# A change to a kernel

A Trainium2 kernel in raw Bass. Each change is traced through the code before it is run; then its result is given, and at the end why.

## The inputs

From the reference program:

~~~python
D_MODEL = 1024
BATCH = 1
SEQ = 512
DEPTH = 1
NSA_HEADS = 16
NSA_KV_GROUPS = 2
NSA_HEADS_PER_GROUP = NSA_HEADS // NSA_KV_GROUPS
NSA_HEAD_DIM = 64
CMP_BLOCK = 32
CMP_STRIDE = 16
CMP_HIDDEN = 256
SLC_BLOCK = 64
SLC_TOPN = 16
WINDOW = 512
Q_BLOCK = 128
ROPE_THETA = 500000.0
ROPE_DIM = NSA_HEAD_DIM // 4
FORCED_SCORE = 1.0e4
RET_HEADS = 8
RET_KEY_DIM = 64
RET_VAL_DIM = 128
RET_CHUNK = 128
RET_ROPE_THETA = 10000.0
D_FF = 2816
EPS = 1e-6
GN_EPS = 1e-5
NEG_INF = -1e30
NSA_Q_W = NSA_HEADS * NSA_HEAD_DIM
NSA_KV_W = NSA_KV_GROUPS * NSA_HEAD_DIM
NSA_GATE_W = 3 * NSA_HEADS
RET_QK_W = RET_HEADS * RET_KEY_DIM
RET_V_W = RET_HEADS * RET_VAL_DIM
IN_WIDTHS = (NSA_Q_W, NSA_KV_W, NSA_KV_W, NSA_KV_W, NSA_KV_W, NSA_KV_W, NSA_KV_W,
             NSA_GATE_W, RET_QK_W, RET_QK_W, RET_V_W, RET_V_W, 2 * D_MODEL)
D_IN = sum(IN_WIDTHS)
CHUNK = 64
SB_HEADS = 8
SB_HEAD_DIM = 64
SB_WIDTH = SB_HEADS * SB_HEAD_DIM
DA_HEADS = 4
DA_HEAD_DIM = 64
N_SUB = 3
NEG = -1e30
def setup_inputs(seed=0):
    out = dict(first_inputs(seed))
    for name, value in second_inputs(seed + 1).items():
        if name != "x":
            out[name + "_2"] = value
    return out
def setup_inputs(seed=0):
    import zlib
    import numpy as np
    out = dict(_drawn_inputs(seed))
    spreads = {}
    factors = {'ffn1_norm': 5.087,
     'mix_norm': 3.817,
     'cmp_pos_emb': 15.469,
     'ret_gn_gain': 22.806,
     'ffn2_norm': 19.424,
     'final_norm': 7.937,
     'b_ada_2': 3.785,
     'da_lambda_q1_2': 64.0,
     'da_lambda_k1_2': 64.0,
     'da_subln_2': 19.064,
     'norm_pre_2': 4.032,
     'norm_post_2': 4.082,
     'da_lambda_q2_2': 8.0,
     'da_lambda_k2_2': 7.623}
    for name, (base, spread) in spreads.items():
        noise = np.random.default_rng([zlib.crc32(name.encode()), seed]).standard_normal(out[name].shape)
        drawn = base * np.exp(spread * noise) if base else spread * noise
        out[name] = __import__('jax').numpy.asarray(drawn.astype(out[name].dtype))
    for name, factor in factors.items():
        out[name] = (out[name] * factor).astype(out[name].dtype)
    return out
~~~

## The kernel

This version passes the check below. Parts that the changes do not touch are left out, as marked.

~~~python
import math
from contextlib import ExitStack
import numpy as np
import concourse.bass as bass
from concourse import mybir
F32 = mybir.dt.float32
F32R = mybir.dt.float32r
BF16 = mybir.dt.bfloat16
ALU = mybir.AluOpType
ACT = mybir.ActivationFunctionType
AX = mybir.AxisListType
P = 128
T = 512
TB = T // P
D = 1024
KD = D // P
# ... lines 17 to 19 left out
GN_EPS = 1e-5
DH = 64
SCALE = DH ** -0.5
N_CMP = (T - 32) // 16 + 1
UNIT = 1024
RING = 4
LOOKAHEAD = 3
# ... lines 27 to 33 left out
ADA_HALF = ADA_N // 2
ADA_STAGES = ("a.ffn2", "b.ffn1")
DOWN_TILES = (8, 8, KF - 16)
VG_W = 2 * P + 48
# ... lines 38 to 43 stand in the diff
        ("a.ffn1.up", *ffn_up), ("a.ffn1.down", *ffn_down),
        ("a.in.fm", [UNIT] * 4, 5), ("a.in.vg", [2 * VG_W] * 4, 1), ("a.in.vr", [UNIT] * 4, 2),
# ... lines 46 to 49 left out
        ("b.in.fm", [UNIT] * 4, 4), ("b.in.tm", [UNIT] * 4, 2),
# ... lines 51 to 53 left out
    out, unit, off = {}, 0, 0
# ... lines 55 to 63 left out
    def sem(self, name):
        if name not in self.sems:
            self.sems[name] = self.stack.enter_context(self.nc.semaphore(name))
        return self.sems[name]
    def to(self, name, *event, by=1):
        self.count[name] = self.count.get(name, 0) + by
        assert (name, event) not in self.made, (name, event)
        self.made[name, event] = self.count[name]
        return by
    def at(self, name, *event):
        if self.known is None:
            return 1
        return self.known[name, event]
class Kernel:
    def __init__(self, nc, dram, out, known, stack):
        self.nc, self.dram, self.out, self.stack = nc, dram, out, stack
        self.plan, self.n_units, _ = stream_plan()
        self.signals = Signals(nc, stack, known)
        self.sem, self.to, self.at = self.signals.sem, self.signals.to, self.signals.at
        self.met = {}
        self.place_tiles()
    def place(self, offset, *specs):
        got = []
        for name, shape, dtype in specs:
            got.append(self.nc.alloc_sbuf_tensor_at(name, list(shape), dtype, offset=offset))
            offset += int(np.prod(shape[1:])) * (2 if dtype == BF16 else 4)
            offset = (offset + 31) // 32 * 32
        assert offset <= self.nc.sbuf_usable_end, (specs[0][0], offset)
        return got, offset
    def place_tiles(self):
        nc, place = self.nc, self.place
# ... lines 95 to 105 left out
        (self.sq, self.ssq, self.tmp), region = place(
            squares, ("sq", [P, 2, T], F32), ("ssq", [P, T], F32), ("tmp", [P, 4, T], F32))
        (self.y1,), _ = place(start + KD * T * 4, ("y_over_hs", [P, KD, T], F32))
        (self.a_s,), behind = place(region, ("ffn_act", [P, 2, KF, T], F32R))
        (self.masks,), _ = place(behind, ("masks", [P, 2, P], F32))
        (ada_w,), _ = place(behind, ("ada_w", [P, 2, ADA_CHUNK], F32))
        self.ada_w, self.ada_acc = (ada_w[:, 0, :], ada_w[:, 1, :], self.sq[:, 1, :]), (self.rs_in, self.ssq)
        self.ps = self.stack.enter_context(nc.psum_tensor("ps", [P, 8, T], F32))
        self.vec = lambda j: self.vecs[:, j, :]
        self.h_parts = (self.hs[:, 0], self.hs[:, 1])
        self.lam = self.rs_in[:, 0:384].rearrange("p (a n) -> p a n", n=64)
        self.rs, self.eps, self.col_in = self.sq[:, 0, :], self.tiny[:, 14:15], self.coef[:, 6, 0:4]
        (pqr, self.vg, self.gates, self.vr), _ = place(
            region, ("pqr", [P, 20, T], F32), ("vg", [P, TB, 5, DH + 1], F32), ("gates", [P, TB, 54], F32),
            ("vr", [P, TB, D], F32))
# ... lines 121 to 130 stand in the diff
            ("perm_n", [P, P], F32), ("cmp_cos", [P, 32], F32), ("cmp_sin", [P, 32], F32),
            ("cmp_bias", [P, 8, 32], F32), ("cmp_mask", [P, 8, 32], F32))
        (self.kc_raw, self.kc, self.vc, self.pc, self.pct), behind = place(
            after_vg, ("kc_raw", [P, N_CMP], F32), ("kc", [P, N_CMP], F32), ("vc", [P, 2, P], F32),
            ("pc", [P, 8, 32], F32), ("pct", [P, 2 * P], F32))
        (self.cx, self.cxs, self.hid, self.hid_rows), end = place(
# ... lines 137 to 145 left out
        (self.scratch_n,), _ = place(region + 8 * T * 4, ("rope_scratch", [P, T], F32))
        self.scratch_cmp = self.tmp[:, 2, :]
        (self.ret_hi, self.ret_lo, self.att_hi, self.att_lo), _ = place(
            region + 12 * T * 4, ("ret_hi", [P, KD, T], F32R), ("ret_lo", [P, KD, T], F32R),
            ("att_hi", [P, KD, T], F32R), ("att_lo", [P, KD, T], F32R))
        (self.mixed_a, self.mix_parts), _ = place(region, ("mixed_a", [P, KD, T], F32), ("mix_parts", [P, 2, KD, T], F32R))
# ... lines 152 to 156 left out
        (self.sb_work, self.sp_hi, self.sp_lo, self.tri), _ = place(
            parts, ("sb_work", [P, 5 * T // 2], F32), ("sp_hi", [P, 5 * T // 2], F32R),
            ("sp_lo", [P, 5 * T // 2], F32R), ("tri", [P, 2, P], F32R))
        (self.v_slot,), _ = place(squares + 2 * 5 * T // 2 * 4, ("v_slot", [P, 2, TB, P], F32))
# ... lines 161 to 163 left out
        (self.pt_d, self.distance, self.slope, self.mean, self.gained), _ = place(
            parts, ("turned_d", [P, 3 * self.PT_AT + T], F32), ("distance", [P, T], F32R), ("slope", [P, 2, P], F32R),
            ("mean", [P, P], F32), ("gained", [P, T], F32))
        self.slopes = self.p2[:, 17, 0:8]
        (self.da_out,), _ = place(region + 8 * T * 4, ("da_out", [P, 2, 4, T], F32R))
        (self.sb_out,), _ = place(region, ("sb_out", [P, 2, 4, T], F32R))
        (self.mixed_b,), _ = place(behind, ("mixed_b", [P, KD, T], F32))
        (self.y2,), _ = place(region, ("y_over_region", [P, KD, T], F32))
    def meet(self, e):
        n = self.met[e.engine] = self.met.get(e.engine, 0) + 1
        e.drain().then_inc(self.sem("met"), 1)
        e.wait_ge(self.sem("met"), 4 * n)
# ... lines 176 to 188 left out
    def act_split(self, g):
# ... lines 190 to 195 left out
        nc.scalar.activation(self.split[:, s, 0, :], self.raw[:, s, :], ACT.Copy).then_inc(self.sem("unit_hi"), 1)
    def pool_split(self, g):
        if g >= self.n_units:
            return
        nc, s = self.nc, g % RING
        nc.gpsimd.wait_ge(self.sem("unit_hi"), g + 1)
        nc.gpsimd.tensor_tensor(self.split[:, s, 1, :], self.raw[:, s, :], self.split[:, s, 0, :].bitcast(F32),
                                ALU.subtract).then_inc(self.sem("unit_lo"), 1)
    def units(self, name):
        ph = self.plan[name]
        per = len(ph["widths"])
        return [(t, u, ph["unit"] + t * per + u) for t in range(ph["n"]) for u in range(per)]
# ... lines 208 to 221 left out
        nc, sem, to, at = self.nc, self.sem, self.to, self.at
        nc.tensor.wait_ge(sem("ssq"), at("ssq", n, KD - 2))
# ... lines 224 to 228 left out
        nc, sem, to, at = self.nc, self.sem, self.to, self.at
# ... lines 230 to 234 left out
        nc, sem, to, at = self.nc, self.sem, self.to, self.at
# ... lines 236 to 244 left out
        nc, sem, to = self.nc, self.sem, self.to
        nc.scalar.activation(out, square, ACT.Sqrt, bias=self.eps, scale=1.0 / D).then_inc(sem("root"), to("root", n))
# ... lines 247 to 253 left out
        nc, sem, to, at = self.nc, self.sem, self.to, self.at
        column = self.tiny[:, 4:8] if column is None else column
        nc.vector.wait_ge(sem("root"), at("root", n))
        nc.vector.reciprocal(column, self.tiny[:, 0:4]).then_inc(sem("rstd"), to("rstd", n))
        nc.vector.wait_ge(sem("rstd"), at("rstd", n))
# ... lines 259 to 263 left out
        nc, sem, to, at = self.nc, self.sem, self.to, self.at
# ... lines 265 to 273 left out
        nc, sem, to = self.nc, self.sem, self.to
# ... lines 275 to 277 left out
        nc, sem, to, at = self.nc, self.sem, self.to, self.at
# ... lines 279 to 283 left out
        nc, sem, to, at = self.nc, self.sem, self.to, self.at
# ... lines 285 to 291 left out
        nc, sem, to, at = self.nc, self.sem, self.to, self.at
# ... lines 293 to 296 left out
    def dve_two_roots(self, n, after):
        nc, sem, to, at = self.nc, self.sem, self.to, self.at
        mean, inverse, both = (self.tiny[:, k:k + 4] for k in (0, 4, 8))
# ... lines 300 to 310 left out
        nc.vector.reciprocal(second, root).then_inc(sem("rstd"), to("rstd", after))
        nc.vector.wait_ge(sem("rstd"), at("rstd", after))
# ... lines 313 to 323 left out
    def dve_normed_to_hs(self, n, gain, rs, shift=None):
        nc, sem, to, at = self.nc, self.sem, self.to, self.at
        def scale(j):
# ... lines 327 to 338 left out
        nc, sem, to, at = self.nc, self.sem, self.to, self.at
# ... lines 340 to 347 left out
        nc, sem, to, at = self.nc, self.sem, self.to, self.at
# ... lines 349 to 354 left out
        nc, sem, to, at = self.nc, self.sem, self.to, self.at
# ... lines 356 to 375 left out
        nc, sem, to, at = self.nc, self.sem, self.to, self.at
# ... lines 377 to 412 left out
        nc, sem, to, at = self.nc, self.sem, self.to, self.at
# ... lines 414 to 451 left out
        nc, sem, to, at = self.nc, self.sem, self.to, self.at
# ... lines 453 to 501 left out
        self.nc.vector.memset(self.ssq[:, :], 0.0).then_inc(self.sem("ssq"), self.to("ssq", n, -1))
# ... lines 503 to 505 left out
        nc, sem, to, at = self.nc, self.sem, self.to, self.at
# ... lines 507 to 509 left out
        nc.vector.wait_ge(sem("ssq"), at("ssq", n, j - 1))
        nc.vector.tensor_tensor(self.ssq[:, :], self.ssq[:, :], self.sq[:, j % 2, :], ALU.add).then_inc(
            sem("ssq"), to("ssq", n, j))
    def act_square(self, n, j, src):
        nc, sem, to, at = self.nc, self.sem, self.to, self.at
        if j >= 2:
            nc.scalar.wait_ge(sem("ssq"), at("ssq", n, j - 2))
        nc.scalar.activation(self.sq[:, j % 2, :], src, ACT.Square).then_inc(sem("squared"), to("squared", n, j))
    def act_square_residual(self, gain=None):
        def residual(stage, j, bank, g):
# ... lines 520 to 523 left out
            if gain is not None:
                if j >= 2:
                    nc.scalar.wait_ge(sem("ssq_gained"), at("ssq_gained", n, j - 2))
                nc.scalar.activation(self.tmp[:, j % 2, :], self.x[:, j, :], ACT.Square,
                                     scale=gain[:, j:j + 1]).then_inc(sem("squared_gained"), to("squared_gained", n, j))
# ... lines 529 to 539 left out
    def dve_add_residual(self, scale, late=None, gained=False):
# ... lines 541 to 562 left out
    def dve_add_normed(self, n, y, post):
        nc, sem, to, at = self.nc, self.sem, self.to, self.at
        self.dve_rstd(post)
        nc.vector.wait_ge(sem("rstd_rows"), at("rstd_rows", post))
        def scale(j):
# ... lines 568 to 578 left out
        nc, sem, to, at = self.nc, self.sem, self.to, self.at
# ... lines 580 to 583 left out
    def pe_fm_tile(self, g, bank, src, k_from=0, k_n=KD, ready=None):
# ... lines 585 to 591 left out
        nc, sem, to, at = self.nc, self.sem, self.to, self.at
# ... lines 593 to 605 left out
    def act_fm_project(self, name, dst, late=False):
        nc, sem, to, at = self.nc, self.sem, self.to, self.at
        for t, u, g in self.units(name):
# ... lines 609 to 612 left out
            if not late and u % 2 == 0:
                nc.scalar.wait_ge(sem("unit_used"), g + 1)
                nc.scalar.activation(dst[:, 4 * t + u, :], self.ps[:, u, :], ACT.Copy).then_inc(
                    sem("fm_act"), to("fm_act", name, t, u))
    def dve_fm_project(self, name, dst, late=False):
        nc, sem, to, at = self.nc, self.sem, self.to, self.at
# ... lines 619 to 621 left out
        for t, u, g in self.units(name):
            if late:
                nc.vector.wait_ge(sem("unit_used"), g + 1)
                nc.vector.tensor_tensor(dst[:, 4 * t + u, :], self.ps[:, u, :], self.rs_in[:, :], ALU.mult).then_inc(
                    sem("fm_dve"), to("fm_dve", name, t, u))
            elif u % 2 == 1:
                nc.vector.wait_ge(sem("unit_used"), g + 1)
                nc.vector.tensor_copy(dst[:, 4 * t + u, :], self.ps[:, u, :]).then_inc(
                    sem("fm_dve"), to("fm_dve", name, t, u))
    TM_BANK = {("a.in.vg", 0): 4, ("a.in.vr", 0): 0, ("a.in.vr", 1): 4, ("b.in.tm", 0): 4, ("b.in.tm", 1): 0}
    def pe_tm_project(self, name, width):
        nc, sem, to, at = self.nc, self.sem, self.to, self.at
        fm = name[0] + ".in.fm"
        for t, u, g in self.units(name):
            bank = self.TM_BANK[name, t]
            if bank == 0 and u == 0:
                last = self.plan[fm]["n"] - 1
                for v in range(4):
                    e = "fm_dve" if fm == "a.in.fm" or v % 2 == 1 else "fm_act"
                    nc.tensor.wait_ge(sem(e), at(e, fm, last, v))
            if name == "a.in.vr" and t == 1 and u == 0:
                nc.tensor.wait_ge(sem("tm_act"), at("tm_act", "a.in.vg", 0, 2))
                nc.tensor.wait_ge(sem("tm_dve"), at("tm_dve", "a.in.vg", 0, 3))
            nc.tensor.wait_ge(sem("unit_lo"), g + 1)
            for kk in range(2):
                j = 2 * u + kk
                for b in range(TB):
                    mm = self.three_passes(self.ps[:, bank + b, 0:width], slice(kk * width, (kk + 1) * width),
# ... lines 650 to 655 stand in the diff
            self.act_split(g + LOOKAHEAD)
            if u == 3:
                nc.scalar.wait_ge(sem("unit_used"), g + 1)
                for b in (0, 2):
                    for dst, src in copies(b, t, self.ps[:, self.TM_BANK[name, t] + b, :]):
                        if name[0] == "a":
                            i = nc.scalar.activation(dst, src, ACT.Copy, scale=self.col_in[:, b:b + 1])
                        else:
                            i = nc.scalar.activation(dst, src, ACT.Copy)
                    i.then_inc(sem("tm_act"), to("tm_act", name, t, b))
# ... lines 666 to 671 stand in the diff
                    for dst, src in copies(b, t, self.ps[:, self.TM_BANK[name, t] + b, :]):
                        if name[0] == "a":
# ... lines 674 to 676 left out
                    i.then_inc(sem("tm_dve"), to("tm_dve", name, t, b))
# ... lines 678 to 684 left out
    def sp_ada(self, chunk, u):
        nc, sem, at = self.nc, self.sem, self.at
        for j in ADA_TILES[u]:
            tile = chunk * KD + j
            if chunk % ADA_HALF == 0 and j < ADA_SLOTS:
                nc.sync.wait_ge(sem("unit_used"), self.plan[ADA_STAGES[chunk // ADA_HALF] + ".up"]["unit"] + 2)
# ... lines 691 to 695 left out
    def sp_ada_stage(self, name):
        units, chunk0 = self.units(name), ADA_HALF * ADA_STAGES.index(name[:-3])
# ... lines 698 to 703 left out
    def dve_ada(self, pre, t, u):
        nc, sem, to, at = self.nc, self.sem, self.to, self.at
        chunk = ADA_HALF * ADA_STAGES.index(pre) + t - 1
        if u == 3 and 1 < t <= ADA_HALF + 1:
            cols = slice((chunk - 1) * TB, chunk * TB)
            nc.vector.wait_ge(sem("ada_summed"), chunk)
            nc.vector.tensor_tensor(self.mod[:, cols], self.ps[:, 4, 0:TB], self.b_ada[:, cols], ALU.add).then_inc(
# ... lines 711 to 724 left out
        nc, sem = self.nc, self.sem
# ... lines 726 to 735 left out
    def pe_rope(self, tag, x, perm, bank, n=T):
        self.nc.tensor.matmul(self.ps[:, bank, 0:n], perm, x, start=True, stop=True).then_inc(
            self.sem("rope_permuted"), self.to("rope_permuted", *tag))
    def pool_rope(self, tag, x, cos, scratch, n=T):
        self.nc.gpsimd.tensor_tensor(scratch[:, 0:n], x, cos, ALU.mult).then_inc(
            self.sem("rope_cos"), self.to("rope_cos", *tag))
    def dve_rope(self, tag, out, sin, bank, scratch, n=T):
        nc, sem, to, at = self.nc, self.sem, self.to, self.at
        nc.vector.wait_ge(sem("rope_permuted"), at("rope_permuted", *tag))
        nc.vector.wait_ge(sem("rope_cos"), at("rope_cos", *tag))
        nc.vector.tensor_tensor(out, self.ps[:, bank, 0:n], sin, ALU.mult).then_inc(
# ... lines 747 to 857 stand in the diff
            if t > 0:
                nc.tensor.wait_ge(sem("gr_scaled"), at("gr_scaled", t - 1, u))
            nc.tensor.wait_ge(sem("unit_lo"), g + 1)
            self.pe_fm_tile(g, u, self.h_parts).then_inc(sem("unit_used"), 1)
    def act_gate_retention(self):
        nc, sem, to, at = self.nc, self.sem, self.to, self.at
        for t, u, g in self.units("a.in.gr"):
            tile, x = t * 4 + u, self.tmp[:, u, :]
# ... lines 866 to 869 left out
            nc.scalar.activation(self.ret_hi[:, tile, :], x, ACT.Copy).then_inc(sem("ret_hi"), to("ret_hi", t, u))
            nc.scalar.activation(self.att_hi[:, tile, :], self.pq[:, tile, :], ACT.Copy).then_inc(
                sem("att_hi"), to("att_hi", t, u))
    def dve_gate_retention(self):
        nc, sem, to, at = self.nc, self.sem, self.to, self.at
        for t, u, g in self.units("a.in.gr"):
# ... lines 876 to 882 left out
            nc.vector.tensor_tensor(x, x, self.pr[:, tile, :], ALU.mult).then_inc(sem("gr_mul"), to("gr_mul", t, u))
            nc.vector.wait_ge(sem("ret_hi"), at("ret_hi", t, u))
            nc.vector.tensor_tensor(self.ret_lo[:, tile, :], x, self.ret_hi[:, tile, :].bitcast(F32),
                                    ALU.subtract).then_inc(sem("ret_lo"), to("ret_lo", t, u))
# ... lines 887 to 892 left out
    def dve_compress(self):
        nc, sem, to, at = self.nc, self.sem, self.to, self.at
        for kv in range(2):
            for g in range(2):
                rows = slice(64 * g, 64 * g + 64)
                for par in range(2):
                    i = nc.vector.tensor_tensor(
                        self.cx[64 * par:64 * par + 64, kv, :, g * N_CMP:(g + 1) * N_CMP],
# ... lines 901 to 906 stand in the diff
        nc.vector.tensor_tensor(flat(self.cxs[:, 1, :, :, :]), flat(self.cx[:, :, :, :]),
                                flat(self.cxs[:, 0, :, :, :]).bitcast(F32), ALU.subtract).then_inc(
# ... lines 909 to 920 left out
    def pool_compress(self):
        self.nc.gpsimd.wait_ge(self.sem("vc"), self.at("vc", "k"))
        self.pool_rope(("cmp",), self.kc_raw[:, :], self.cmp_cos[:, 0:N_CMP], self.scratch_cmp, n=N_CMP)
    def act_compress(self):
        nc, sem, to, at = self.nc, self.sem, self.to, self.at
        flat = lambda a: a.rearrange("p a b c -> p (a b c)")
        nc.scalar.wait_ge(sem("cx"), at("cx"))
        nc.scalar.activation(flat(self.cxs[:, 0, :, :, :]), flat(self.cx[:, :, :, :]), ACT.Copy).then_inc(
            sem("cx_hi"), to("cx_hi"))
# ... lines 930 to 935 stand in the diff
        nc.scalar.wait_ge(sem("hid_turned"), at("hid_turned"))
        nc.scalar.activation(self.hid[:, :, :, :].rearrange("p a b n -> p (a b n)"), self.ps[:, 2, 0:8 * N_CMP],
                             ACT.Copy).then_inc(sem("hid"), to("hid"))
        nc.scalar.activation(self.gates[:, :, :], self.gates[:, :, :], ACT.Sigmoid)
    def pe_compress(self):
        nc, sem, to, at = self.nc, self.sem, self.to, self.at
        nc.tensor.wait_ge(sem("cx_lo"), at("cx_lo"))
        for t, u, g in self.units("a.cmp"):
            kv, part = u // 4, u % 4
            nc.tensor.wait_ge(sem("unit_lo"), g + 1)
            for jj in range(4):
                j = part * 4 + jj
                mm = self.three_passes(self.ps[0:2 * N_CMP, kv, 0:2 * P], slice(jj * 256, (jj + 1) * 256),
# ... lines 949 to 954 stand in the diff
                c = (2 * kv + hf) * 2 * N_CMP
                mm = nc.tensor.transpose(self.ps[:, 2, c:c + 2 * N_CMP], self.hid_rows[:, kv, hf * P:(hf + 1) * P],
                                         self.ident[0:2 * N_CMP, 0:2 * N_CMP])
        mm.then_inc(sem("hid_turned"), to("hid_turned"))
        nc.tensor.wait_ge(sem("hid"), at("hid"))
        for g in range(2):
# ... lines 961 to 963 left out
            for hf in range(2):
                mm = nc.tensor.matmul(self.ps[0:N_CMP, 5 + g, 0:64], self.hid[:, 1, hf, g * N_CMP:(g + 1) * N_CMP],
# ... lines 966 to 971 stand in the diff
        return self.ps[:, first + off // T, off % T:off % T + n]
    def act_split_q(self, e, src, q_parts, z, scale=1.0):
        nc, sem, to = self.nc, self.sem, self.to
        for r in range(2):
            i = nc.scalar.activation(q_parts[64 * r:64 * r + 64, z, r, :], src[64 * r:64 * r + 64, :], ACT.Copy,
                                     scale=scale)
        i.then_inc(sem("q_hi"), to("q_hi", *e))
    def dve_split_q(self, e, src, q_parts, z, scale=1.0):
        nc, sem, to, at = self.nc, self.sem, self.to, self.at
# ... lines 981 to 987 left out
        nc, sem, to = self.nc, self.sem, self.to
# ... lines 989 to 1006 left out
        nc, sem, at = self.nc, self.sem, self.at
# ... lines 1008 to 1026 left out
        nc, sem, to, at = self.nc, self.sem, self.to, self.at
# ... lines 1028 to 1040 left out
        nc, sem, to, at = self.nc, self.sem, self.to, self.at
        bank = self.pe_turn_bank("t", p, i)
        nc.tensor.wait_ge(sem("scaled_n"), at("scaled_n", p, i))
        j = 0
        for kind, b, _ in self.SCORE_BANKS[i]:
# ... lines 1046 to 1052 left out
        bank = self.ps[:, self.turn_bank("t", p, i), :]
        for kind, b, _ in self.SCORE_BANKS[i]:
# ... lines 1055 to 1138 left out
    def dve_cmp_gated(self, t):
        nc, sem, to, at = self.nc, self.sem, self.to, self.at
        pc, small = self.pc[:, :, 0:N_CMP], self.cmp_small
# ... lines 1142 to 1365 left out
    def pe_stick_breaking(self):
# ... lines 1367 to 1374 left out
        def times_v(m):
# ... lines 1376 to 1381 left out
            for kb in range(TB):
                off, n = SPANS[kb]
# ... lines 1384 to 1386 left out
        def sums(m):
            nc.tensor.wait_ge(sem("sp_lo"), at("sp_lo", m, 2))
            for a in SPAN_ORDER:
                self.pe_sb_score(m, a, False)
                for b in range(a, TB):
                    off, n = SPANS[b]
# ... lines 1393 to 1441 left out
    def dve_stick_breaking(self):
        nc, sem, to, at = self.nc, self.sem, self.to, self.at
        def add(m):
# ... lines 1445 to 1899 left out
    def dve_start(self):
# ... lines 1901 to 1904 left out
        nc.vector.memset(self.ps[:, 6, :], 0.0).then_inc(sem("ssq"), to("ssq", n, -1))
# ... lines 1906 to 1910 left out
        for j in range(KD - 1):
            nc.vector.wait_ge(sem("squared"), at("squared", n, j))
            nc.vector.wait_ge(sem("ssq"), at("ssq", n, j - 1))
            total = self.ps[:, 6, :]
            nc.vector.tensor_tensor(self.ssq[:, :] if j == KD - 2 else total, self.sq[:, j % 2, :], total,
                                    ALU.add).then_inc(sem("ssq"), to("ssq", n, j))
        nc.vector.wait_ge(sem("ident_landed"), 16)
    def act_tables(self, *tables):
        for dst, name in tables:
            self.nc.scalar.dma_start(dst, self.dram[name]).then_inc(self.sem("tables"), 16)
    def tables_here(self, e, n):
        e.wait_ge(self.sem("tables"), 16 * n)
    TABLES_A, TABLES_SB = 12, 15
    def dve_setup(self):
# ... lines 1925 to 1932 left out
        nc.vector.tensor_reduce(self.tiny[:, 0:2], self.lam[:, 4:6, :], AX.X, ALU.add).then_inc(
# ... lines 1934 to 1937 left out
    def act_setup(self):
        nc, sem, to, at = self.nc, self.sem, self.to, self.at
        nc.scalar.wait_ge(sem("lam"), at("lam", "sums"))
        nc.scalar.activation(self.tiny[:, 2:4], self.tiny[:, 0:2], ACT.Exp).then_inc(sem("lam"), to("lam", "exp"))
    def shift(self, s):
        return self.mod[:, 3 * s * KD:(3 * s + 1) * KD]
    def dve_modulation(self, *stages):
        nc, sem, to, at = self.nc, self.sem, self.to, self.at
        nc.vector.wait_ge(sem("ada_out"), ADA_N if 2 in stages else ADA_HALF)
        for s in stages:
            _, scale, gate = (self.mod[:, (3 * s + j) * KD:(3 * s + j + 1) * KD] for j in range(3))
# ... lines 1949 to 1956 left out
    def tensor(self):
        nc, sem, at = self.nc, self.sem, self.at
        self.pe_ffn("a.ffn1")
# ... lines 1960 to 1969 stand in the diff
        self.meet(nc.tensor)
        self.pe_gate_retention()
# ... lines 1972 to 2000 left out
    def scalar(self):
# ... lines 2002 to 2005 left out
        self.act_fm_project("a.in.fm", self.pqr, late=True)
        self.act_tables((self.cos_r[:, :], "cos_r"), (self.sin_r[:, :], "sin_r"), (self.perm_r[:, :], "perm_r"),
                        (self.cos_n[:, :], "cos_n"), (self.sin_n[:, :], "sin_n"), (self.perm_n[:, :], "perm_n"),
                        (self.cmp_cos[:, :], "cmp_cos"), (self.cmp_sin[:, :], "cmp_sin"),
# ... lines 2010 to 2021 stand in the diff
        self.meet(nc.scalar)
# ... lines 2023 to 2051 left out
    def vector(self):
# ... lines 2053 to 2056 left out
        self.dve_fm_project("a.in.fm", self.pqr, late=True)
        nc.vector.memset(self.vg[:, :, :, DH:DH + 1], 1.0)
        nc.vector.memset(self.vg[:, :, 4, 0:DH], 0.0)
        nc.vector.memset(self.gates[:, :, :], 0.0).then_inc(sem("cleared"), to("cleared", "vg"))
# ... lines 2061 to 2070 stand in the diff
        self.meet(nc.vector)
        self.dve_gate_retention()
# ... lines 2073 to 2075 left out
        self.dve_ffn("a.ffn2", self.dve_add_residual(0.5, gained=True), hook=self.dve_ada)
# ... lines 2077 to 2102 left out
    def pool_stage(self, name):
        for t, u, g in self.units(name):
            self.pool_split(g + LOOKAHEAD)
    def pool_ffn(self, pre):
        self.pool_stage(pre + ".up")
        self.pool_stage(pre + ".down")
    def gpsimd(self):
        nc, sem, at = self.nc, self.sem, self.at
        tile = self.tmp_at
        for g in range(LOOKAHEAD):
            self.pool_split(g)
# ... lines 2114 to 2124 stand in the diff
        self.pool_nsa()
        self.meet(nc.gpsimd)
        self.pool_stage("a.in.gr")
        self.meet(nc.gpsimd)
        self.pool_merge("a.merge", self.mixed_a)
        self.pool_stage("a.out")
# ... lines 2131 to 2169 left out
def shape_constants():
# ... lines 2171 to 2187 left out
    cc, cs, _ = rope_table(DH // 4, 500000.0, ends)
# ... lines 2189 to 2213 left out
def lay_out(a):
    split = np.cumsum([1024, 128, 128, 128, 128, 128, 128, 48, 512, 512, 1024, 1024, 2048])
    q, kc, vc, ks, vs, kw, vw, ga, qr, kr, vr, gr, gm = np.split(a["w_in"][0], split[:-1], axis=1)
    parts = []
    add = lambda x: parts.append(np.ascontiguousarray(x).reshape(-1))
# ... lines 2219 to 2241 left out
    ret = tiles(a["w_branch_ret"][0].reshape(8, P, D)[heads].reshape(D, D))
# ... lines 2243 to 2258 left out
    vecs = [col(a["ffn1_norm"]), col(a["mix_norm"]), a["ret_gn_gain"][0][heads].T, col(a["ffn2_norm"]),
# ... lines 2260 to 2271 left out
def kernel(**inputs):
# ... lines 2273 to 2278 left out
    for _ in range(2):
        nc = bacc.Bacc("TRN2", target_bir_lowering=False, num_devices=1)
        dram = {n[3:]: nc.dram_tensor(n, v.shape, mybir.dt.from_np(v.dtype), kind="ExternalInput").ap()
# ... lines 2282 to 2289 left out
~~~

## The check

Each version is built for the chip and then run in the instruction-level simulator with its race detector on. The run must end, and the outputs must be finite and agree with the reference within bounds. A version can fail by a data race, a semaphore race, a deadlock, NaN or inf, wrong values, a read of memory that it has not written, or a refusal by the build. The simulator fills memory that was never written with NaN and refuses most reads of bytes that still belong to an earlier tile.

## Change 1, to the kernel above

~~~diff
--- before.py
+++ after.py
@@ -38,6 +38,7 @@
 NEG = -1.0e30
 SPANS = {0: (0, T), 1: (T, T - P), 3: (2 * T - P, P), 2: (2 * T, T - 2 * P)}
 SPAN_ORDER = (0, 1, 3, 2)
+RET_SPANS = (SPANS, {2: (5 * T // 2, T - 2 * P), 0: (3 * T, T), 1: (4 * T, T - P), 3: (5 * T - P, P)})
 def stream_plan():
     ffn_up, ffn_down = ([UNIT] * 4, KF // 2), ([w * P for w in DOWN_TILES] * 4, 2)
     plan = [
@@ -121,10 +122,15 @@
         after_vg = region + 20 * T * 4 + TB * (5 * (DH + 1) + 54) * 4 + 32 & ~31
         after_vr = after_vg + TB * D * 4
         self.pqr, self.pq, self.pr = pqr, pqr[:, 0:12, :], pqr[:, 12:20, :]
-        (self.cos_r, self.sin_r, self.perm_r, self.decay, self.sd, self.bn, self.mv), _ = place(
+        (self.cos_r, self.sin_r, self.perm_r, self.decay, self.sd, self.bn, self.mv, o_ret), ret_end = place(
             after_vr, ("cos_r", [P, T], F32), ("sin_r", [P, T], F32), ("perm_r", [P, P], F32),
-            ("decay", [P, 2, T], F32), ("decayed", [P, TB, T], F32), ("bn", [P, TB, 6], F32), ("mv", [P, 2, TB, 2], F32))
+            ("decay", [P, 2, T], F32), ("decayed", [P, 2, 5 * T // 2], F32), ("bn", [P, TB, 6], F32),
+            ("mv", [P, 2, TB, 2], F32), ("o_ret", [P, TB, P], F32))
+        self.o_ret = (o_ret, self.ssq[:, :].rearrange("p (b n) -> p b n", b=TB))
+        self.ret_roped = ((self.tmp[:, 0, :], self.tmp[:, 1, :]), (self.tmp[:, 2, :], self.tmp[:, 3, :]))
+        self.ret_cos = (self.sq[:, 0, :], self.sq[:, 1, :])
         tables = nc.sbuf_usable_end - 8064 & ~31
+        assert ret_end <= tables
         (self.pos, self.w2, self.cos_n, self.sin_n, self.perm_n, self.cmp_cos, self.cmp_sin, self.cmp_bias,
          self.cmp_mask), _ = place(
             tables, ("pos", [P, 2, 16], F32), ("w2", [P, 2, 2, 64], F32), ("cos_n", [P, T], F32), ("sin_n", [P, T], F32),
@@ -650,6 +656,8 @@
                                            self.hs[:, 0, j, b * P:(b + 1) * P], self.hs[:, 1, j, b * P:(b + 1) * P],
                                            g % RING, j == 0, j == KD - 1, weight_moves=True)
             mm.then_inc(sem("unit_used"), 1)
+            if (name, t, u) == ("a.in.vr", 1, 1):
+                self.pe_ret_first_rope()
     def act_tm_project(self, name, copies):
         nc, sem, to, at = self.nc, self.sem, self.to, self.at
         for t, u, g in self.units(name):
@@ -666,6 +674,10 @@
     def dve_tm_project(self, name, copies):
         nc, sem, to, at = self.nc, self.sem, self.to, self.at
         for t, u, g in self.units(name):
+            if (name, t, u) == ("a.in.vr", 1, 3):
+                self.tables_here(nc.vector, self.TABLES_A)
+                for z in range(2):
+                    self.dve_ret_rope(0, z, z)
             if u == 3:
                 nc.vector.wait_ge(sem("unit_used"), g + 1)
                 for b in (1, 3):
@@ -747,111 +759,166 @@
             sem("rope_sin"), to("rope_sin", *tag))
         nc.vector.wait_ge(sem("rope_sin"), at("rope_sin", *tag))
         nc.vector.tensor_tensor(out, out, scratch[:, 0:n], ALU.add).then_inc(sem("roped"), to("roped", *tag))
-    def ret_slots(self):
-        o = [s.rearrange("p (b n) -> p b n", b=TB) for s in (self.tmp[:, 3, :], self.sq[:, 0, :])]
-        return (self.tmp[:, 0, :], self.tmp[:, 1, :]), (self.tmp[:, 2, :], self.sq[:, 1, :]), o
+    def ret_span(self, h, kb):
+        off, n = RET_SPANS[h % 2][kb]
+        return self.ps[:, off // T, off % T:off % T + n]
+    def ret_decayed(self, h, kb):
+        off, n = RET_SPANS[h % 2][kb]
+        off -= 5 * T // 2 * (h % 2)
+        return self.sd[:, h % 2, off:off + n]
+    def pe_ret_rope(self, i, z, bank=7):
+        self.pe_rope(("ret", i, z), self.pr[:, i + 4 * z, :], self.perm_r[:, :], bank)
+    def pe_ret_first_rope(self):
+        nc, sem, at = self.nc, self.sem, self.at
+        self.tables_here(nc.tensor, self.TABLES_A)
+        for b, e in enumerate(("tm_act", "tm_dve")):
+            nc.tensor.wait_ge(sem(e), at(e, "a.in.vr", 0, b + 2))
+        for z in range(2):
+            self.pe_ret_rope(0, z, z)
+    def pe_ret_scores(self, h):
+        nc, sem, to, at = self.nc, self.sem, self.to, self.at
+        q, k = self.ret_roped[h // 2 % 2]
+        rows = slice(64 * (h % 2), 64 * (h % 2) + 64)
+        if h % 2 == 0:
+            nc.tensor.wait_ge(sem("roped"), at("roped", "ret", h // 2, 1))
+        if h == 1:
+            nc.tensor.wait_ge(sem("tm_act"), at("tm_act", "a.in.vr", 1, 0))
+        for kb in SPAN_ORDER:
+            if h > 1:
+                nc.tensor.wait_ge(sem("decayed"), at("decayed", h - 2, kb))
+            if kb == 2 and h > 0:
+                nc.tensor.wait_ge(sem("decayed"), at("decayed", h - 1, 2))
+            nc.tensor.matmul(self.ret_span(h, kb), k[rows, kb * P:(kb + 1) * P], q[rows, kb * P:T],
+                             start=True, stop=True).then_inc(sem("ret_scored"), to("ret_scored", h, kb))
+    def pe_ret_values(self, h):
+        nc, sem, to, at = self.nc, self.sem, self.to, self.at
+        if h == 0:
+            for e in ("tm_act", "tm_dve"):
+                nc.tensor.wait_ge(sem(e), at(e, "a.in.vr", 1, 2 + (e == "tm_dve")))
+        if h > 1:
+            nc.tensor.wait_ge(sem("ret_normed"), at("ret_normed", h - 2))
+        nc.tensor.wait_ge(sem("decayed"), at("decayed", h, 2))
+        for qb in range(TB):
+            for kb in range(qb + 1):
+                mm = nc.tensor.matmul(self.ps[:, 5 + h % 2, qb * P:(qb + 1) * P],
+                                      self.ret_decayed(h, kb)[:, (qb - kb) * P:(qb - kb + 1) * P],
+                                      self.vr[:, kb, h * P:(h + 1) * P], start=kb == 0, stop=kb == qb)
+        mm.then_inc(sem("ret_pv"), to("ret_pv", h))
+    def pe_ret_turn(self, h):
+        nc, sem, to, at = self.nc, self.sem, self.to, self.at
+        nc.tensor.wait_ge(sem("ret_normed"), at("ret_normed", h))
+        for b in range(TB):
+            mm = nc.tensor.transpose(self.ps[:, 7, b * P:(b + 1) * P], self.o_ret[h % 2][:, b, :], self.ident[:, :])
+        mm.then_inc(sem("ret_turned"), to("ret_turned", h))
     def pe_retention(self):
-        nc, sem, to, at = self.nc, self.sem, self.to, self.at
-        (q_slot, k_slot), _, o_slots = self.ret_slots()
-        for i in range(4):
-            if i > 0:
-                nc.tensor.wait_ge(sem("gained"), at("gained", i - 1, 1))
-            self.pe_rope(("ret", i, 0), self.pr[:, i, :], self.perm_r[:, :], 6)
-            self.pe_rope(("ret", i, 1), self.pr[:, i + 4, :], self.perm_r[:, :], 7)
-            nc.tensor.wait_ge(sem("roped"), at("roped", "ret", i, 1))
-            for r in range(2):
-                rows = slice(64 * r, 64 * r + 64)
-                for kb in range(TB):
-                    if r == 1 or i > 0:
-                        nc.tensor.wait_ge(sem("decayed"), at("decayed", i - (r == 0), 1 - r, kb))
-                    nc.tensor.matmul(self.ps[:, kb, 0:T - kb * P], k_slot[rows, kb * P:(kb + 1) * P],
-                                     q_slot[rows, kb * P:T], start=True, stop=True).then_inc(
-                        sem("ret_scored"), to("ret_scored", i, r, kb))
-                if i > 0:
-                    nc.tensor.wait_ge(sem("ret_normed"), at("ret_normed", i - 1, r))
-                for qb in range(TB):
-                    for kb in range(qb + 1):
-                        if qb == kb:
-                            nc.tensor.wait_ge(sem("decayed"), at("decayed", i, r, kb))
-                        mm = nc.tensor.matmul(self.ps[:, 4 + r, qb * P:(qb + 1) * P],
-                                              self.sd[:, kb, (qb - kb) * P:(qb - kb + 1) * P],
-                                              self.vr[:, kb, (2 * i + r) * P:(2 * i + r + 1) * P],
-                                              start=kb == 0, stop=kb == qb)
-                mm.then_inc(sem("ret_pv"), to("ret_pv", i, r))
-            for r in range(2):
-                nc.tensor.wait_ge(sem("ret_normed"), at("ret_normed", i, r))
-                for b in range(TB):
-                    mm = nc.tensor.transpose(self.ps[:, 6 + r, b * P:(b + 1) * P], o_slots[r][:, b, :],
-                                             self.ident[:, :])
-                mm.then_inc(sem("ret_turned"), to("ret_turned", i, r))
+        nc, sem, at = self.nc, self.sem, self.at
+        for h in range(9):
+            i, z = h // 2 + 1, h % 2
+            if h < 8:
+                self.pe_ret_scores(h)
+            if i < 4:
+                if h == 0:
+                    nc.tensor.wait_ge(sem("tm_dve"), at("tm_dve", "a.in.vr", 1, 3))
+                if h in (1, 2):
+                    nc.tensor.wait_ge(sem("rope_sin"), at("rope_sin", "ret", 1, h - 1))
+                if h > 2:
+                    nc.tensor.wait_ge(sem("gained"), at("gained", h - 3))
+                self.pe_ret_rope(i, z)
+            if h > 0:
+                self.pe_ret_values(h - 1)
+            if h > 1:
+                if i < 4:
+                    nc.tensor.wait_ge(sem("rope_sin"), at("rope_sin", "ret", i, z))
+                elif h > 2:
+                    nc.tensor.wait_ge(sem("gained"), at("gained", h - 3))
+                self.pe_ret_turn(h - 2)
+    def pool_ret_cos(self, i, z):
+        nc, sem, at = self.nc, self.sem, self.at
+        if i > 0:
+            nc.gpsimd.wait_ge(sem("roped"), at("roped", "ret", i - 1, z))
+        self.pool_rope(("ret", i, z), self.pr[:, i + 4 * z, :], self.cos_r[:, :], self.ret_cos[z])
+    def pool_ret_first_cos(self):
+        nc, sem, at = self.nc, self.sem, self.at
+        self.tables_here(nc.gpsimd, self.TABLES_A)
+        nc.gpsimd.wait_ge(sem("fm_dve"), at("fm_dve", "a.in.fm", self.plan["a.in.fm"]["n"] - 1, 3))
+        for z in range(2):
+            self.pool_ret_cos(0, z)
     def pool_retention(self):
-        nc, sem, at = self.nc, self.sem, self.at
-        _, scratch, _ = self.ret_slots()
-        for i in range(4):
+        for i in range(1, 4):
             for z in range(2):
-                if i > 0:
-                    nc.gpsimd.wait_ge(sem("roped"), at("roped", "ret", i - 1, z))
-                self.pool_rope(("ret", i, z), self.pr[:, i + 4 * z, :], self.cos_r[:, :], scratch[z])
-    def act_decay(self, i):
-        self.nc.scalar.dma_start(self.decay[:, :, :], self.dram["decay"][2 * i:2 * i + 2].rearrange("h p n -> p h n")
-                                 ).then_inc(self.sem("decay_landed"), 16)
+                self.pool_ret_cos(i, z)
+    def act_decay(self, h):
+        self.nc.scalar.dma_start(self.decay[:, h % 2, :], self.dram["decay"][h]).then_inc(
+            self.sem(f"decay_landed{h % 2}"), 16)
+    def act_ret_gained(self, h):
+        nc, sem, to, at = self.nc, self.sem, self.to, self.at
+        nc.scalar.wait_ge(sem("ret_turned"), at("ret_turned", h))
+        tile = h // 2 + 4 * (h % 2)
+        nc.scalar.activation(self.pr[:, tile, :], self.ps[:, 7, :], ACT.Copy, scale=self.vecs[:, 2, tile:tile + 1]
+                             ).then_inc(sem("gained"), to("gained", h))
     def act_retention(self):
         nc, sem, to, at = self.nc, self.sem, self.to, self.at
-        for i in range(4):
-            if i > 0:
-                nc.scalar.wait_ge(sem("decayed"), at("decayed", i - 1, 1, TB - 1))
-                self.act_decay(i)
-            for r in range(2):
-                nc.scalar.wait_ge(sem("ret_moments"), at("ret_moments", "inverse", i, r))
-                st = self.small[:, 12 * r:12 * r + 12]
-                nc.scalar.activation(st[:, 8:12], st[:, 4:8], ACT.Sqrt).then_inc(sem("ret_rstd"), to("ret_rstd", i, r))
-            for r in range(2):
-                nc.scalar.wait_ge(sem("ret_turned"), at("ret_turned", i, r))
-                nc.scalar.activation(self.pr[:, i + 4 * r, :], self.ps[:, 6 + r, :], ACT.Copy,
-                                     scale=self.vecs[:, 2, i + 4 * r:i + 4 * r + 1]).then_inc(
-                    sem("gained"), to("gained", i, r))
+        for h in range(9):
+            if 1 < h + 1 < 7:
+                nc.scalar.wait_ge(sem("decayed"), at("decayed", h - 1, 2))
+                self.act_decay(h + 1)
+            if h > 0:
+                nc.scalar.wait_ge(sem("ret_moments"), at("ret_moments", "inverse", h - 1))
+                st = self.small[:, 12 * ((h - 1) % 2):12 * ((h - 1) % 2) + 12]
+                nc.scalar.activation(st[:, 8:12], st[:, 4:8], ACT.Sqrt).then_inc(sem("ret_rstd"), to("ret_rstd", h - 1))
+            if h > 1:
+                self.act_ret_gained(h - 2)
+    def dve_ret_decay(self, h):
+        nc, sem, to, at = self.nc, self.sem, self.to, self.at
+        nc.vector.wait_ge(sem(f"decay_landed{h % 2}"), 16 * (h // 2 + 1))
+        if h > 1:
+            nc.vector.wait_ge(sem("ret_pv"), at("ret_pv", h - 2))
+        for kb in SPAN_ORDER:
+            n = T - kb * P
+            if kb != 3:
+                nc.vector.wait_ge(sem("ret_scored"), at("ret_scored", h, 3 if kb == 1 else kb))
+            nc.vector.tensor_tensor(self.ret_decayed(h, kb), self.ret_span(h, kb), self.decay[:, h % 2, 0:n],
+                                    ALU.mult).then_inc(sem("decayed"), to("decayed", h, kb))
+    def dve_ret_moments(self, h):
+        nc, sem, to, at = self.nc, self.sem, self.to, self.at
+        out, st, mv = self.ps[:, 5 + h % 2, :], self.small[:, 12 * (h % 2):12 * (h % 2) + 12], self.mv[:, h % 2]
+        nc.vector.wait_ge(sem("ret_pv"), at("ret_pv", h))
+        for b in range(TB):
+            ins = nc.vector.bn_stats(self.bn[:, b, :], out[:, b * P:(b + 1) * P])
+        ins.then_inc(sem("ret_moments"), to("ret_moments", "stats", h))
+        nc.vector.wait_ge(sem("ret_moments"), at("ret_moments", "stats", h))
+        nc.vector.memset(self.tiny[:, 15:16], 0.0)
+        for b in range(TB):
+            ins = nc.vector.bn_aggr(mv[:, b, :], self.bn[:, b, :])
+        ins.then_inc(sem("ret_moments"), to("ret_moments", "moments", h))
+        nc.vector.wait_ge(sem("ret_moments"), at("ret_moments", "moments", h))
+        nc.vector.tensor_scalar(st[:, 0:4], mv[:, :, 1], GN_EPS, None, ALU.add).then_inc(
+            sem("ret_moments"), to("ret_moments", "var", h))
+        nc.vector.wait_ge(sem("ret_moments"), at("ret_moments", "var", h))
+        nc.vector.reciprocal(st[:, 4:8], st[:, 0:4]).then_inc(sem("ret_moments"), to("ret_moments", "inverse", h))
+    def dve_ret_norm(self, h):
+        nc, sem, to, at = self.nc, self.sem, self.to, self.at
+        nc.vector.wait_ge(sem("ret_rstd"), at("ret_rstd", h))
+        if h > 1:
+            nc.vector.wait_ge(sem("ret_turned"), at("ret_turned", h - 2))
+        for b in range(TB):
+            rstd = 12 * (h % 2) + 8 + b
+            ins = nc.vector.tensor_scalar(self.o_ret[h % 2][:, b, :], self.ps[:, 5 + h % 2, b * P:(b + 1) * P],
+                                          self.mv[:, h % 2, b, 0:1], self.small[:, rstd:rstd + 1],
+                                          ALU.subtract, ALU.mult)
+        ins.then_inc(sem("ret_normed"), to("ret_normed", h))
+    def dve_ret_rope(self, i, z, bank=7):
+        self.dve_rope(("ret", i, z), self.ret_roped[i % 2][z], self.sin_r[:, :], bank, self.ret_cos[z])
     def dve_retention(self):
-        nc, sem, to, at = self.nc, self.sem, self.to, self.at
-        slots, scratch, o_slots = self.ret_slots()
-        for i in range(4):
-            for z in range(2):
-                if i > 0:
-                    nc.vector.wait_ge(sem("ret_scored"), at("ret_scored", i - 1, 1, TB - 1))
-                self.dve_rope(("ret", i, z), slots[z], self.sin_r[:, :], 6 + z, scratch[z])
-            nc.vector.wait_ge(sem("decay_landed"), 16 * (i + 1))
-            for r in range(2):
-                for kb in range(TB):
-                    n = T - kb * P
-                    nc.vector.wait_ge(sem("ret_scored"), at("ret_scored", i, r, kb))
-                    if kb == 0 and (r == 1 or i > 0):
-                        nc.vector.wait_ge(sem("ret_pv"), at("ret_pv", i - (r == 0), 1 - r))
-                    nc.vector.tensor_tensor(self.sd[:, kb, 0:n], self.ps[:, kb, 0:n], self.decay[:, r, 0:n],
-                                            ALU.mult).then_inc(sem("decayed"), to("decayed", i, r, kb))
-            for r in range(2):
-                out, st = self.ps[:, 4 + r, :], self.small[:, 12 * r:12 * r + 12]
-                nc.vector.wait_ge(sem("ret_pv"), at("ret_pv", i, r))
-                for b in range(TB):
-                    ins = nc.vector.bn_stats(self.bn[:, b, :], out[:, b * P:(b + 1) * P])
-                ins.then_inc(sem("ret_moments"), to("ret_moments", "stats", i, r))
-                nc.vector.wait_ge(sem("ret_moments"), at("ret_moments", "stats", i, r))
-                nc.vector.memset(self.tiny[:, 15:16], 0.0)
-                for b in range(TB):
-                    ins = nc.vector.bn_aggr(self.mv[:, r, b, :], self.bn[:, b, :])
-                ins.then_inc(sem("ret_moments"), to("ret_moments", "moments", i, r))
-                nc.vector.wait_ge(sem("ret_moments"), at("ret_moments", "moments", i, r))
-                nc.vector.tensor_scalar(st[:, 0:4], self.mv[:, r, :, 1], GN_EPS, None, ALU.add).then_inc(
-                    sem("ret_moments"), to("ret_moments", "var", i, r))
-                nc.vector.wait_ge(sem("ret_moments"), at("ret_moments", "var", i, r))
-                nc.vector.reciprocal(st[:, 4:8], st[:, 0:4]).then_inc(sem("ret_moments"), to("ret_moments", "inverse", i, r))
-            for r in range(2):
-                nc.vector.wait_ge(sem("ret_rstd"), at("ret_rstd", i, r))
-                if i > 0:
-                    nc.vector.wait_ge(sem("ret_turned"), at("ret_turned", i - 1, r))
-                for b in range(TB):
-                    ins = nc.vector.tensor_scalar(o_slots[r][:, b, :], self.ps[:, 4 + r, b * P:(b + 1) * P],
-                                                  self.mv[:, r, b, 0:1], self.small[:, 12 * r + 8 + b:12 * r + 9 + b],
-                                                  ALU.subtract, ALU.mult)
-                ins.then_inc(sem("ret_normed"), to("ret_normed", i, r))
+        for h in range(9):
+            if h < 8:
+                self.dve_ret_decay(h)
+            if h < 6:
+                self.dve_ret_rope(h // 2 + 1, h % 2)
+            if h > 1:
+                self.dve_ret_norm(h - 2)
+            if h > 0:
+                self.dve_ret_moments(h - 1)
     def pe_gate_retention(self):
         nc, sem, at = self.nc, self.sem, self.at
         for t, u, g in self.units("a.in.gr"):
@@ -901,6 +968,7 @@
                         self.shifted(self.pq[rows, 8 + kv, :], par),
                         self.pos[rows, par, :].unsqueeze(2).to_broadcast([64, 16, N_CMP]), ALU.add)
         i.then_inc(sem("cx"), to("cx"))
+        self.dve_ret_norm(7)
         flat = lambda a: a.rearrange("p a b c -> p (a b c)")
         nc.vector.wait_ge(sem("cx"), at("cx"))
         nc.vector.wait_ge(sem("cx_hi"), at("cx_hi"))
@@ -930,6 +998,7 @@
         for t, u, g in self.units("a.cmp"):
             self.act_split(g + LOOKAHEAD)
         nc.scalar.wait_ge(sem("unit_used"), g + 1)
+        self.act_ret_gained(7)
         for kv in range(2):
             i = nc.scalar.activation(self.hid_rows[:, kv, :], self.ps[0:2 * N_CMP, kv, 0:2 * P], ACT.Gelu_apprx_tanh)
         i.then_inc(sem("hid_rows"), to("hid_rows"))
@@ -949,6 +1018,8 @@
                                        self.cxs[:, 0, kv, j, :], self.cxs[:, 1, kv, j, :], g % RING, j == 0, j == 15,
                                        weight_moves=True)
             mm.then_inc(sem("unit_used"), 1)
+        nc.tensor.wait_ge(sem("gained"), at("gained", 6))
+        self.pe_ret_turn(7)
         nc.tensor.wait_ge(sem("hid_rows"), at("hid_rows"))
         for kv in range(2):
             for hf in range(2):
@@ -966,6 +1037,7 @@
                                       self.w2[:, 1, hf, :], start=hf == 0, stop=hf == 1)
         mm.then_inc(sem("compressed"), to("compressed"))
         nc.tensor.wait_ge(sem("vc"), at("vc", "k"))
+        nc.tensor.wait_ge(sem("gained"), at("gained", 7))
         self.pe_rope(("cmp",), self.kc_raw[:, :], self.perm_n[:, :], 7, n=N_CMP)
     def span(self, first, block):
         off, n = SPANS[block]
@@ -1960,10 +2032,7 @@
         self.pe_fm_project("a.in.fm", "a.in")
         self.pe_tm_project("a.in.vg", VG_W)
         self.pe_tm_project("a.in.vr", 512)
-        self.meet(nc.tensor)
-        self.tables_here(nc.tensor, self.TABLES_A)
         self.pe_retention()
-        self.meet(nc.tensor)
         self.pe_compress()
         self.meet(nc.tensor)
         self.pe_nsa()
@@ -2010,12 +2079,11 @@
                         (self.cmp_bias[:, :, :], "cmp_bias"), (self.cmp_mask[:, :, :], "cmp_mask"),
                         (self.pos[:, :, :], "pos"), (self.w2[:, :, :, :], "cmp_w2"))
         self.act_decay(0)
+        self.act_decay(1)
         nc.scalar.wait_ge(sem("cleared"), at("cleared", "vg"))
         self.act_tm_project("a.in.vg", self.vg_copies)
         self.act_tm_project("a.in.vr", self.vr_copies)
-        self.meet(nc.scalar)
         self.act_retention()
-        self.meet(nc.scalar)
         self.act_compress()
         self.meet(nc.scalar)
         self.act_nsa()
@@ -2061,10 +2129,7 @@
         nc.vector.wait_ge(sem("cleared"), at("cleared", "vg"))
         self.dve_tm_project("a.in.vg", self.vg_copies)
         self.dve_tm_project("a.in.vr", self.vr_copies)
-        self.meet(nc.vector)
-        self.tables_here(nc.vector, self.TABLES_A)
         self.dve_retention()
-        self.meet(nc.vector)
         self.dve_compress()
         self.meet(nc.vector)
         self.dve_nsa()
@@ -2114,11 +2179,11 @@
         self.pool_ffn("a.ffn1")
         self.pool_stage("a.in.fm")
         self.pool_stage("a.in.vg")
-        self.pool_stage("a.in.vr")
-        self.meet(nc.gpsimd)
-        self.tables_here(nc.gpsimd, self.TABLES_A)
+        for t, u, g in self.units("a.in.vr"):
+            self.pool_split(g + LOOKAHEAD)
+            if (t, u) == (1, 0):
+                self.pool_ret_first_cos()
         self.pool_retention()
-        self.meet(nc.gpsimd)
         self.pool_stage("a.cmp")
         self.pool_compress()
         self.meet(nc.gpsimd)
~~~

### Trace

1. The diff, hunk by hunk.
 - `RET_SPANS`: two PSUM layouts, by head parity.
 - Tiles: `decayed` becomes [P, 2, 1280]; `o_ret` is added; `ssq`, `tmp` and `sq` become the second output, roped slots and cos scratch; `assert ret_end <= tables` is added.
 - `pe_tm_project` and `dve_tm_project` start the first rotary pair inside `a.in.vr`, in banks 0 and 1.
 - The retention block becomes a per-head pipeline: scores in banks 0 to 4, values in 5 and 6, ropes and turns in 7, decay semaphores `decay_landed0` and `decay_landed1`.
 - The compress functions of DVE, ACT and PE take over the tail of head 7.
 - Top level: two `meet` calls go from each of four engines; ACT calls `act_decay(0)` and `act_decay(1)`; Pool emits the first cos after unit (1, 0).

2. Spans. Even heads: block 0 is bank 0; block 1 is bank 1, columns 0 to 383; block 3 starts at 896, bank 1, columns 384 to 511; block 2 starts at 1024, bank 2, columns 0 to 255. Odd heads: block 2 starts at 1280, bank 2, columns 256 to 511; block 0 at 1536 is bank 3; block 1 at 2048 is bank 4, columns 0 to 383; block 3 at 2432 is bank 4, columns 384 to 511. No span crosses a bank. `off -= 5 * T // 2 * (h % 2)` gives 0 to 1279 in `sd` for both parities, which fits.

3. Can PE write a bank that DVE still reads? Bank 2 serves both parities. For `kb == 2` and h > 0 PE waits for `decayed(h - 1, 2)`, which is DVE's last read of the earlier head. Within bank 1, DVE's `kb == 1` read waits for `ret_scored(h, 3)`, so both writes are finished before it starts. When head 2 rewrites bank 1, `pe_ret_values(0)` has already run in iteration h = 1 behind `wait_ge(decayed(0, 2))`. The Trainium skill's PSUM page says that two engines on one bank and quadrant at once are an error; these waits keep them apart.

4. First rope. PE reaches `pe_ret_first_rope` after unit (1, 1), with vr tile 1 accumulating in banks 4 to 7. It waits for `tm_act` b = 2 and `tm_dve` b = 3 of tile 0, so banks 0 to 3 have been copied out. DVE runs `dve_ret_rope(0, z, z)` at unit (1, 3), before its wait on `unit_used`; the permutes come earlier in PE's order, and Pool's cos comes after unit (1, 0). Pool's cos waits for the last `fm_dve`, which DVE makes before the vg copies. No cycle closes here. Scores of head 0 wait for `roped(0, 1)`, so banks 0 and 1 are free.

5. Bank 7 and the removed first `meet`. The rope for i = 1, z = 0 waits for `tm_dve` of tile 1, b = 3, which is bank 7. Head 1's scores wait for `tm_act` b = 0, bank 4. Values of head 0 wait for b = 2 and b = 3, and completion of the later copy on the same queues covers bank 5 through the FIFO order of those engines. Turns wait for `rope_sin(i, z)` or for `gained(h - 3)`. These accesses close.

6. Decay loads: does every head get its row? The start queues `act_decay(0)` and `act_decay(1)`. In `act_retention` the load sits under `if 1 < h + 1 < 7:` and calls `self.act_decay(h + 1)`, for h in `range(9)`.
 - h = 0: 1 < 1 is false.
 - h = 1: 1 < 2 < 7, waits for `decayed(0, 2)`, loads row 2.
 - h = 3: loads row 4.
 - h = 5: 1 < 6 < 7, loads row 6.
 - h = 6: 7 < 7 is false, nothing is loaded.
 - h = 7 and h = 8: false.
 Rows loaded are therefore 0 to 6. Row 7 has no load here.

7. Semaphore counts for that. `act_decay` increments `decay_landed{h % 2}` by 16. `decay_landed0` receives rows 0, 2, 4, 6, total 64. `decay_landed1` receives rows 1, 3, 5, total 48. DVE waits with `16 * (h // 2 + 1)`: head 1 needs 16, head 3 needs 32, head 5 needs 48, and head 6 needs 64 on semaphore 0, all met. Head 7 needs 16 * 4 = 64 on `decay_landed1`, which stops at 48.

8. Could another line supply row 7? The names `decay_landed0` and `decay_landed1` are created by this change, and only `act_decay` increments them. Its printed callers are the two at the start and the one in the loop. The unchanged code used pair indices 0 to 3 with a single `decay_landed`, so a call for index 7 among untouched lines would have sliced rows 14 to 16 of an eight-head table. Nothing printed makes the missing 16.

9. What follows. DVE calls `dve_ret_decay(h)` for h < 8, so it reaches head 7 and stops before its first multiply. `decayed(7, 2)` is never made, and PE stops in `pe_ret_values(7)` at h = 8. `ret_pv(7)` and `ret_moments(inverse, 7)` never come; ACT stops in its h = 8 trip. Pool later stops when its splits and `meet` lack partners. The wait is a raw number rather than an `at` lookup, so the two-pass event table does not catch it at trace time.

10. Remaining places. Head 7's tail has `dve_ret_norm(7)` after the `cx` writes; `dve_ret_moments(7)` would already have waited for `ret_pv(7)`, so reads of `vr` by then are done. PE's compress rope in bank 7 waits for `gained(7)`. Space: `decayed` grows by 512 floats and `o_ret` adds 512, which is 4096 bytes per partition. The total cannot be formed because `region` is set in lines left out; the new assert guards it, and the verdict cannot rest on it. New operands repeat operations and memories legal for their engines: Pool touches SBUF only.

11. Weighing: the bank sharing and early ropes are ordered by the quoted waits. The missing increment is certain on every schedule: DVE waits for 64 on a semaphore that reaches 48, and all four engines stall behind it. The forecast is a hang in retention at head 7.

Verdict before the run: it deadlocks (chance of passing: 3 in 100).

### Result

The version deadlocked.

~~~text
DeadlockException: Deadlock detected!
simulate(): machine quiescent with 27 timeline(s) still parked — deadlock:
  core 0 I-14936: parked on SemWait { wait: SyncWait { sync_type: semaphore, id: 213, ant_name: Some("decay_landed1"), wait_mode: sem_ge_imm, wait_value: Some(64), wait_reg: None }, receive_overhead_ns: 11 }
  core 0 I-18273: parked on SemWait { wait: SyncWait { sync_type: semaphore, id: 214, ant_name: Some("ret_moments"), wait_mode: sem_ge_imm, wait_value: Some(28), wait_reg: None }, receive_overhead_ns: 8 }
  core 0 I-21182: parked on SemWait { wait: SyncWait { sync_type: semaphore, id: 251, ant_name: Some("unit_hi"), wait_mode: sem_ge_imm, wait_value: Some(104), wait_reg: None }, receive_overhead_ns: 35 }
[cut]
~~~

## Trying a fix

Steps 6 and 7 found it: the first parked wait is DVE's for head 7, 64 on `decay_landed1`, which stops at 48. The next is ACT's in trip 7: 28 is `inverse` of head 6, earlier than step 9 placed it. Row 7 must be loaded behind `decayed(5, 2)`.

~~~diff
--- before.py
+++ after.py
@@ -860,5 +860,5 @@
         nc, sem, to, at = self.nc, self.sem, self.to, self.at
         for h in range(9):
-            if 1 < h + 1 < 7:
+            if 1 < h + 1 < 8:
                 nc.scalar.wait_ge(sem("decayed"), at("decayed", h - 1, 2))
                 self.act_decay(h + 1)
~~~

At h = 6 ACT now waits for `decayed(5, 2)`, the last read of decay slot 1 by head 5, and loads row 7, so `decay_landed1` reaches 64. At h = 7 the bound stops a load of row 8. No space or event is added. The risk is a race in the tail of head 7 or in left-out tile overlaps, which the hang kept from running; the printed waits there appear to close. Chance of passing: 85 in 100.

The patched version passed the check.

The pass confirms that head 7 now gets its row and its last 16, and in the simulator no second fault showed behind the hang. It does not prove a chip run, since the patched version was not run on one. The patch cures the fault: it only widens the bound by one trip, and its load waits for `decayed(5, 2)`, as the loop's earlier loads wait for theirs. Nothing of the change is given up.

## Why change 1 failed

A wait for a count ends only if the increments made for it reach that count, and a load issued ahead needs a bound that admits the last index: `h + 1` has to reach 7. Before the change one `act_decay(i)` loaded both rows of a pair, and `range(4)` with two rows a load covered all eight.

A chip would hang too: by the printed code nothing else raises that semaphore, and the Trainium skill's hang page lists unsatisfiable semaphore waits as a cause of hangs (chip: not run).

The trace in hindsight. The forecast was right. Steps 6 and 7 decided it: rows 0 to 6 loaded, 48 against 64.

Step 9 is false in two places. "PE stops in `pe_ret_values(7)` at h = 8": PE stops in trip h = 7, in `pe_ret_turn(5)`, since `ret_normed(5)` comes from DVE's trip 7, after the blocked decay. "ACT stops in its h = 8 trip": ACT stops at h = 7, on the inverse of head 6.

The space doubt of step 10 was already settled by the first run: it got past the build, so `assert ret_end <= tables` held. The pass of the patched version agrees with the orderings of steps 3 to 5, but the output shown does not tell whether the check tests two engines on one bank at different bytes; for that the printed waits are the ground. Step 10 is right that the total rests on left-out lines, but its reason, that `region` is set in them, is false: a printed `place` call sets `region`, and it is the `squares` passed to that call that is left out.

To carry over. When a paired loop is split into single trips with loads issued ahead under a bound, list every index loaded, including the preloads, and compare each semaphore's total with the last wait on it.
